# A change to a kernel

A Trainium2 kernel in raw Bass. Each change is traced through the code before it is run; then its result is given, and at the end why.

## The inputs

From the reference program:

~~~python
D_MODEL = 1024
BATCH = 1
SEQ = 256
DEPTH = 1
HEAD_DIM = 64
N_HEADS_A = D_MODEL // (2 * HEAD_DIM)
N_HEADS_B = D_MODEL // (2 * HEAD_DIM)
WIDTH_A = N_HEADS_A * HEAD_DIM
WIDTH_B = N_HEADS_B * HEAD_DIM
MIX_WIDTH = WIDTH_A + WIDTH_B
N_IDX_HEADS = 8
IDX_DIM = 64
TOPK_MAX = 256
D_FF = 2816
N_BUCKETS = 32
MAX_DISTANCE = 128
SPARSE_BLOCK = 32
SB_BLOCK = 128
N_SUBLAYERS = 3
N_MOD = 3 * N_SUBLAYERS
EPS = 1e-6
IN_SIZES = [WIDTH_A, WIDTH_A, WIDTH_A, N_IDX_HEADS * IDX_DIM, IDX_DIM, N_IDX_HEADS,
            WIDTH_B, WIDTH_B, WIDTH_B]
IN_COLS = sum(IN_SIZES)
IN_SPLITS = list(np.cumsum(IN_SIZES)[:-1])
FOURIER_GROUPS = 4
FOURIER_WIDTH = D_MODEL // 2
FOURIER_GROUP_DIM = FOURIER_WIDTH // FOURIER_GROUPS
MLA_HEADS = 8
QK_NOPE_DIM = 64
QK_ROPE_DIM = 32
V_HEAD_DIM = (D_MODEL // 2) // MLA_HEADS
Q_LORA_RANK = 384
KV_LORA_RANK = 256
Q_BLOCK = 128
ROPE_THETA = 10000.0
NORM_EPS = 1e-6
N_ADA = 9
SPLIT_1 = FOURIER_WIDTH
SPLIT_2 = SPLIT_1 + Q_LORA_RANK
def setup_inputs(seed=0):
    out = dict(first_inputs(seed))
    for name, value in second_inputs(seed + 1).items():
        if name != "x":
            out[name + "_2"] = value
    return out
def setup_inputs(seed=0):
    import zlib
    import numpy as np
    out = dict(_drawn_inputs(seed))
    spreads = {}
    factors = {'g_out_a': 5.218,
     'g_out_b': 5.179,
     'ada_b_2': 4.914,
     'ffn1_norm_2': 8.0,
     'mix_norm_2': 8.0,
     'q_norm_2': 8.0,
     'w_q_up_2': 8.0,
     'kv_norm_2': 8.0,
     'w_kv_up_2': 3.713,
     'w_mla_out_2': 3.765,
     'ffn2_norm_2': 55.033,
     'final_norm_2': 8.753}
    for name, (base, spread) in spreads.items():
        noise = np.random.default_rng([zlib.crc32(name.encode()), seed]).standard_normal(out[name].shape)
        drawn = base * np.exp(spread * noise) if base else spread * noise
        out[name] = __import__('jax').numpy.asarray(drawn.astype(out[name].dtype))
    for name, factor in factors.items():
        out[name] = (out[name] * factor).astype(out[name].dtype)
    return out
~~~

## The kernel

This version passes the check below. Parts that the changes do not touch are left out, as marked.

~~~python
import itertools
from contextlib import ExitStack
import concourse.bass as bass
from concourse import mybir
F32 = mybir.dt.float32
F32R = mybir.dt.float32r
I32 = mybir.dt.int32
ALU = mybir.AluOpType
ACT = mybir.ActivationFunctionType
AX = mybir.AxisListType
P = 128
D = 1024
S = 256
T = S // P
KD = D // P
# ... lines 16 to 19 left out
PIECE = 2048
# ... lines 21 to 24 left out
CAUSAL = 384
# ... lines 26 to 40 left out
def program(nc, a, out):
    ctx = ExitStack()
    with ctx:
# ... lines 44 to 50 left out
        nT = sb("nT", [P, KD, S])
        assert nc.sbuf_base == nT_at + 4 * KD * S
        nT_both = sb("nT_both", [P, KD, 2, S], F32R)
        nT_hi, nT_lo = nT_both[:, :, 0, :], nT_both[:, :, 1, :]
# ... lines 55 to 67 left out
        def view(name, base, at, k):
            return nc.alloc_sbuf_tensor_at(name, [P, k, S], F32R, offset=base + 4 * at).ap()
# ... lines 70 to 77 left out
        mod_col = sb("mod_col", [P, 6, 2, KD])
        c_in = sb("c_in", [P, 2, KD])
        c_act = sb("c_act", [P, 2, KD])
# ... lines 81 to 88 left out
        ps = ctx.enter_context(nc.psum_tensor("ps", [P, 8, NB], F32))
        toe_dram = nc.dram_tensor("toe_scratch", [P * CAUSAL], F32, kind="Internal").ap()
        gate_dram = nc.dram_tensor("gate_scratch", [6, D], F32, kind="Internal").ap()
        def carve(at, *shape):
# ... lines 93 to 95 left out
            assert at + n <= ARENA, (at, shape)
            v = arena[:, at:at + n]
# ... lines 98 to 171 left out
        first_loaded = [sem(f"first_loaded{i}") for i in range(KD)]
# ... lines 173 to 186 left out
        n_tr = sem("n_tr")
        n_ready = sem("n_ready")
        n_act = sem("n_act")
        h_half = sem("h_half")
        n_hi = sem("n_hi")
        n_lo = sem("n_lo")
# ... lines 193 to 272 left out
        def fold_bank(group):
            if group in FOLDS[:3]:
                return (1, 4, 5)[FOLDS.index(group)]
# ... lines 276 to 281 left out
        def folded_to(group):
            i = FOLDS.index(group)
# ... lines 284 to 292 left out
        ORDER2 = ["uf 0", "uf 1", "q 0", "q 1", "kv 0", "kv 1", "g0 0", "g0 1", "kv_up", "g1 0", "q_up 0", "q_up 1", "g1 1",
                  "g2 0", "g2 1", "g3 0", "g3 1", "fourier 0", "mla 0", "fourier 1", "mla 1",
                  "out 0 0", "out 0 1", "out 1 0", "out 1 1"]
        SLOTS2 = [SLOT_E, SLOT_B] + [(SLOT_A, SLOT_D, SLOT_B)[i % 3] for i in range(19)] + [SLOT_B, SLOT_D, SLOT_A, SLOT_B]
        AFTER = {"F0": "M1", "M1": "F1", "F1": "F2", "F2": "M2", "M2": "F3", "F3": "end"}
        POST = {"F0": 0, "M1": 1, "F1": 2}
        RMS = [f"F0 {t}" for t in range(T)]
        for stage, after in AFTER.items():
            if stage == "M1":
                RMS += ["index keys", "M1 out b", "M1 out a"]
            if stage == "M2":
                RMS += ["q latent", "kv latent"]
# ... lines 305 to 311 stand in the diff
        TRB = {"F0": 0, "M1": 8, "O1": 16, "F1": 20, "F2": 28, "M2": 36, "O2": 44, "F3": 48}
# ... lines 313 to 331 stand in the diff
            return 1 + t if f == "F0" else T + 4 * (NORM[f] - 1) + 2 * t + 2
        def raw(s, n=PIECE):
            return e_raw[:, 0:n] if s == SLOT_E else w_raw[:, s, 0:n]
        def hi(s, n=PIECE):
            return e_hi[:, 0:n] if s == SLOT_E else w_hi[:, s, 0:n]
        def lo(s, n=PIECE):
            return e_lo[:, 0:n] if s == SLOT_E else w_lo[:, s, 0:n]
        def norm_bank(f, t, pair):
            if f == "F0":
                return 4 + t + 2 * (pair // 2)
            if f in ("F1", "F3"):
                return ((4, 5, 6, 7), (2, 3, 4, 5))[t][pair]
            return ((4, 5, 2, 3), (6, 7, 4, 5))[t][pair]
        def norm_at(f, t, pair, i):
            at = (2 * (pair % 2) if f == "F0" else 0) + i
            return ps[:, norm_bank(f, t, pair), at * P:(at + 1) * P]
        def wait(e, s, v):
            if not (isinstance(v, int) and v <= 0):
                e.wait_ge(s, v)
        def gate_up(f, half, c):
            first = isinstance(c, int) and c == 0
            if half:
                if first:
                    return FIRST_B[f], B0[f] if FIRST_B[f] == SLOT_B else D0[f]
                return SLOT_B, c + (B0[f] if FIRST_B[f] == SLOT_B else B0[f] - 1)
            if first:
                return SLOT_E, E0[f]
            return SLOT_A, c + (A0[f] - 1)
        def wide(f, c):
# ... lines 361 to 365 left out
        def wide_at(f, c):
            return c + (NC - 2) * (FFN.index(f) - 1)
# ... lines 368 to 373 left out
        def piece2(name):
            i = ORDER2.index(name)
# ... lines 376 to 380 left out
        def seq1(what):
            i = SEQ1.index(what)
# ... lines 383 to 402 left out
        def rms_ready(e, name):
            e.wait_ge(rms_done, RMS.index(name) + 1)
# ... lines 405 to 407 left out
        def probs_ready(e, h):
            if h in PT_DVE:
                e.wait_ge(pT_dve, PT_DVE.index(h) + 1)
            else:
                e.wait_ge(pT_out, [g for g in range(H) if g not in PT_DVE].index(h) + 1)
# ... lines 413 to 419 left out
        def _(sp):
# ... lines 421 to 435 left out
            def load_gu(f, half, c):
# ... lines 437 to 440 left out
                for g, w in enumerate((wg, wu)):
# ... lines 442 to 451 left out
            def load_ada(f, half, j):
# ... lines 453 to 455 left out
                src = w.rearrange("(p j) n -> p j n", j=KD)
# ... lines 457 to 460 left out
            def ffn_loads(f, next_e, next_b):
                if f == "F0":
                    sp.wait_ge(first_sum, KD + len(ON_DVE[1]))
                    sp.wait_ge(fold_mm, FOLDS.index("rows 1") + 1)
# ... lines 465 to 485 left out
                with sp.Fori(3 if f == "F0" else 2, KD + 1) as c:
# ... lines 487 to 497 left out
                for i, (_, b, _, post, _) in enumerate(gates[f]):
# ... lines 499 to 507 left out
            src = w1.rearrange("(p j) n -> p j n", j=KD)
            def load_first(half, j):
                dst = first_at[half][j].rearrange("p (m n) -> p m n", n=NB)
                cols = src[:, j, 0:2 * D].rearrange("p (m n) -> p m n", n=D)[:, :, half * NB:(half + 1) * NB]
                sp.dma_start(dst, cols).then_inc(first_loaded[j], 16)
# ... lines 513 to 516 left out
            for j in range(4, KD):
# ... lines 518 to 521 left out
            for j in range(KD):
# ... lines 523 to 527 left out
            sp.wait_ge(first_sum, KD + 2)
# ... lines 529 to 534 left out
            def load2(name):
# ... lines 536 to 540 left out
                what, *at = name.split()
                h = int(at[0])
# ... lines 543 to 548 left out
                elif what == "out":
                    load_k4(s, use, w_out2, 4 * h, int(at[1]) * NB, NB)
# ... lines 551 to 554 left out
            dst = raw(ki_piece[0], KD * 72).rearrange("p (k n) -> p k n", n=72)
            load(*ki_piece, [(dst[:, 4 * j:4 * j + 4], w_in[:, 4 * j:4 * j + 4, 2048:2120]) for j in range(2)])
            for i in range(1, len(GROUPS1)):
                for half in (1, 0):
                    group1(i, half)
                if i == KI + 1:
                    sp.wait_ge(n_lo, TRB["M1"] + 2 * PAIRS)
# ... lines 562 to 593 left out
        def _(pool):
# ... lines 595 to 631 left out
            rms("index keys", stat[:, 14:16], stat[:, 12:14], ki_sq, 1)
# ... lines 633 to 671 left out
        def _(act):
            copy = lambda o, i: act.activation(o, i, ACT.Copy)
            def split_hi(s, use, n=PIECE):
                act.wait_ge(raw_loaded[s], use * 32 + 32)
                wait(act, w_used[s], use)
                copy(hi(s, n), raw(s, n)).then_inc(hi_ready[s], 1)
            def norm_square(f, t):
                if f == "F0":
                    act.wait_ge(x_loaded, 16 * T)
                    act.activation(y_row[:, t, :], x_res[:, t, :], ACT.Square, scale=D ** -0.5, accum_out=stat[:, t:t + 1]).then_inc(sq_done, 1)
                    return
                for n in range(2):
                    act.wait_ge(h_done if n else h_half, 2 * NORM[f] - 1 + t)
                    cols = slice(n * NB, (n + 1) * NB)
                    act.activation(y_row[:, t, cols], x_res[:, t, cols], ACT.Square, scale=D ** -0.5,
                                   accum_out=stat[:, 2 * n + t:2 * n + t + 1]).then_inc(sq_done, 1)
# ... lines 688 to 696 stand in the diff
                    cols_ready(act, f, t, j)
                    copy(nT_hi[:, 2 * j:2 * j + 2, cols], nT[:, 2 * j:2 * j + 2, cols]).then_inc(n_hi, 1)
            def output_squares(stage, t):
                for n in range(2):
                    output_ready(act, stage, t, n)
                    act.activation(y_row[:, t, n * NB:(n + 1) * NB], ps[:, output_at(stage, t) + n, :], ACT.Square, scale=D ** -0.5,
                                   accum_out=stat[:, 56 + 2 * t + n:57 + 2 * t + n]).then_inc(fsq_done, 1)
            def boundary(stage, then=lambda: None):
                f = AFTER[stage]
                if stage in POST:
                    output_squares(stage, 0)
                norm_square(f, 0)
# ... lines 709 to 726 left out
            def body(f, c, extra=None):
                i = FFN.index(f) * NC
                split_hi(*down_piece(f, c - 1))
                if isinstance(c, int) and c == 1:
                    act.wait_ge(row_tr, FFN.index(f) + 1)
# ... lines 732 to 754 left out
            def row_silu_out(f):
                i = FFN.index(f)
                act.wait_ge(row_mm, STAGES.index(f) + 1)
# ... lines 758 to 760 left out
            def ffn(f, next_e=None, next_b=None, n=PIECE):
# ... lines 762 to 770 left out
                act.wait_ge(h_ready, NC * (FFN.index(f) + 1))
                for j in range(2):
                    copy(nT_hi[:, j, :], h_act[:, j, :]).then_inc(ht_hi, 1)
                if next_b:
                    split_hi(*next_b, n)
            def load_c(i):
                act.dma_start(c_in[:, i, :], a[("c", "c_2")[i]].rearrange("a (p j) -> (a p) j", j=KD)).then_inc(c_loaded, 16)
# ... lines 778 to 784 left out
            for blk, rows in enumerate((
                [("b_ada", 72), ("g_pre", 24), ("g_out_a", 4), ("g_out_b", 4)],
                [("ada_b_2", 72), ("ffn1_norm_2", 8), ("mix_norm_2", 8), ("ffn2_norm_2", 8), ("q_norm_2", 3), ("kv_norm_2", 2)],
            )):
                at = 0
                for name, n in rows:
                    v = a[name]
                    v = v.rearrange("a b n -> (a b n)") if len(v.shape) == 3 else v.rearrange("a n -> (a n)")
                    act.dma_start(vec_rows[at:at + n, blk, :], v.rearrange("(r q) -> r q", q=P)).then_inc(small_loaded, 16)
                    at += n
# ... lines 795 to 820 left out
            def row_group(g, i):
                used(act, piece1(0 if g else 1, g))
                for t in range(T):
                    copy(v_row[:, i, t, :], ps[:, 2 * (g % 2) + t, :]).then_inc(grp_out, 1)
# ... lines 825 to 829 left out
            split_hi(*ki_piece, KD * 72)
            split_hi(*piece1(1, 1))
            row_group(0, 1)
# ... lines 833 to 855 left out
            for half in range(2):
                heads = slice(HALF * half, HALF * half + HALF)
# ... lines 858 to 865 left out
            for h in range(H):
                if h == 4:
                    split_hi(*out1[1, 1])
                for t in range(T):
                    act.wait_ge(lmax_ready, h + 1)
                    cols = slice(0, S) if t else slice(S, CAUSAL)
                    act.activation(u_sb[:, h, cols], u_sb[:, h, cols], ACT.Exp,
                                   bias=stat[:, 16 + 2 * h + t:17 + 2 * h + t],
                                   accum_out=trig[:, 0, t, h:h + 1]).then_inc(p_exp, 1)
            row_group(6, 0)
            def ob_hi(j):
                act.wait_ge(n_ready, n_base("O1") + 2 * j + 2)
                copy(nT_hi[:, 4 + 2 * j:6 + 2 * j, :], ob_T[:, 2 * j:2 * j + 2, :]).then_inc(n_hi, 1)
            for h in range(H):
                if h == H - 1:
                    ob_hi(0)
                if h in PT_DVE:
                    out_square(1, 0, PT_DVE.index(h), ob_out)
# ... lines 884 to 890 left out
            for j in range(2):
                act.wait_ge(n_ready, n_base("O1") + 2 * j + 6)
                copy(nT_hi[:, 2 * j:2 * j + 2, :], nT[:, 2 * j:2 * j + 2, :]).then_inc(n_hi, 1)
# ... lines 894 to 914 left out
            def lat_squares(at, n, junk, first):
                act.wait_ge(grp_out, 14 + (4 if first else 6))
                for t in range(T):
                    wait(act, lat_sq, t if first else T + t)
                    act.activation(x_junk(junk)[:, 0:n], lat[:, t, at:at + n], ACT.Square, scale=n ** -0.5,
# ... lines 920 to 983 left out
            def y_hi(j):
                act.wait_ge(n_ready, n_base("O2") + 2 * j + 2)
                copy(nT_hi[:, 2 * j:2 * j + 2, :], nT[:, 2 * j:2 * j + 2, :]).then_inc(n_hi, 1)
# ... lines 987 to 1000 left out
        def _(dve):
            steps = [0]
            def link(ins):
                steps[0] += 1
                ins.then_inc(dve_step, 1)
                dve.wait_ge(dve_step, steps[0])
            def split_lo(s, use, n=PIECE):
                dve.wait_ge(hi_ready[s], use + 1)
                dve.tensor_tensor(lo(s, n), raw(s, n), hi(s, n).bitcast(F32), ALU.subtract).then_inc(lo_ready[s], 1)
            def norm_row(f, t):
                rms_ready(dve, f"{f} {t}")
                for cols in ((slice(0, 2 * P), slice(2 * P, D)) if t == 0 else (slice(0, NB), slice(NB, D))):
                    dve.tensor_scalar(y_row[:, t, cols], x_res[:, t, cols], stat[:, 8 + t:9 + t], None, ALU.mult).then_inc(y_ready, 1)
            def norm_cols(f, t, pair):
# ... lines 1015 to 1020 stand in the diff
            def norm_lo(f, t, pair):
                k, c = slice(2 * pair, 2 * pair + 2), slice(t * P, (t + 1) * P)
                dve.wait_ge(n_hi, pair_count(f, t, pair))
                dve.tensor_tensor(nT_lo[:, k, c], nT[:, k, c], nT_hi[:, k, c].bitcast(F32), ALU.subtract).then_inc(n_lo, 1)
            def fold(acc, at, dst):
                return dve.tensor_reduce(dst, acc[:, at:at + D].rearrange("p (r q) -> p r q", q=Q), AX.X, ALU.add,
                                         apply_transpose=True)
            def fold_all(group):
                f = group.split()[0]
                for half in range(len(ada_steps[f])):
                    dve.wait_ge(ada_done[half], n_ada[f] + KD)
                for i, (at, *_) in enumerate(fold_cols.get(group, [])):
                    last = fold(acc_flat, at, folds[:, i, :])
# ... lines 1034 to 1036 left out
            def mods_out(f):
                dve.wait_ge(fold_mm, FOLDS.index(f) + 1)
                for i, (_, blk, m, r) in enumerate(fold_cols.get(f, [])):
                    kind = 1 if m % 3 == 0 else 0
                    for a in range(P // Q):
                        rows = slice(a * Q, (a + 1) * Q)
                        last = dve.tensor_tensor(mod_col[rows, r, kind, :], ps[rows, fold_bank(f), i * Q + a:(i + 1) * Q:P // Q],
                                                 vec_col[rows, blk, KD * m:KD * m + KD], ALU.add)
                    link(last)
                    if not kind:
                        g = gain_at.get(r, (0, 72))
                        link(dve.scalar_tensor_tensor(mod_col[:, r, 0, :], mod_col[:, r, 0, :], 1.0,
                                                      vec_col[:, g[0], g[1]:g[1] + KD], ALU.add, ALU.mult))
            def gate_out(group, i):
# ... lines 1051 to 1053 left out
                dve.wait_ge(fold_mm, FOLDS.index(group) + 1)
# ... lines 1055 to 1078 left out
            def body(f, c, mods=False, hook=None, extra=None):
                i = FFN.index(f) * NC
# ... lines 1081 to 1115 left out
            def row_h(f):
                i = FFN.index(f)
# ... lines 1118 to 1122 left out
            def ffn(f, next_e=None):
# ... lines 1124 to 1133 left out
                with dve.Fori(3 if f == "F0" else 2, KD + 1) as c:
# ... lines 1135 to 1137 left out
                for j in range(2):
                    dve.wait_ge(ht_hi, NC + h_parts(f) + j)
                    dve.tensor_tensor(nT_lo[:, j, :], h_act[:, j, :], nT_hi[:, j, :].bitcast(F32), ALU.subtract).then_inc(ht_lo, 1)
            def gated(stage, t, n):
# ... lines 1142 to 1145 left out
                if n == 0 and t == 0:
                    dve.wait_ge(gate_loaded[gate_uses[stage][0]], 16 * gate_uses[stage][1])
                cols = slice(n * NB, (n + 1) * NB)
                return dve.tensor_tensor(y_row[:, t, cols], ps[:, output_at(stage, t) + n, :], gate[:, gate_uses[stage][0], cols], ALU.mult)
            def updated(stage, t, n):
                v = slice(n * NB, (n + 1) * NB)
                if stage in POST:
                    ins = dve.scalar_tensor_tensor(x_res[:, t, v], y_row[:, t, v], stat[:, 10 + t:11 + t], x_res[:, t, v],
                                                   ALU.mult, ALU.add)
                else:
                    ins = dve.tensor_tensor(x_res[:, t, v], x_res[:, t, v], y_row[:, t, v], ALU.add)
                ins.then_inc(h_done if n else h_half, 1)
# ... lines 1158 to 1174 stand in the diff
                    split_lo(*next_b)
                residual(stage, 0)
                if next_b and stage not in POST:
                    split_lo(*next_b)
                if f == "end":
                    dve.wait_ge(last_loaded, 16)
                    dve.wait_ge(h_done, 2 * NORM[f] - 1)
                    dve.tensor_tensor(gained_x(0, 0, D), x_res[:, 0, :], last_gain, ALU.mult).then_inc(gained, 1)
                    n0, n1 = slice(0, NB), slice(NB, D)
                    link(gated(stage, 1, 0))
                    updated(stage, 1, 0)
                    dve.wait_ge(h_half, 2 * NORM[f])
                    dve.tensor_tensor(gained_x(1, 0, NB), x_res[:, 1, n0], last_gain[:, n0], ALU.mult).then_inc(gained, 1)
                    link(gated(stage, 1, 1))
                    updated(stage, 1, 1)
                    dve.wait_ge(h_done, 2 * NORM[f])
                    dve.wait_ge(pool_step, 2 + len(RMS))
                    dve.tensor_tensor_reduce(out=y_row[:, 1, n1], in0=x_res[:, 1, n1], in1=x_res[:, 1, n1], op0=ALU.mult, op1=ALU.add,
                                             scale=1.0 / D, scalar=stat[:, 1:2], accum_out=stat[:, 5:6]).then_inc(sq_done, 1)
                    rms_ready(dve, "end 1")
                    dve.scalar_tensor_tensor(y_row[:, 1, n1], x_res[:, 1, n1], stat[:, 9:10], last_gain[:, n1],
# ... lines 1196 to 1201 stand in the diff
                norm_cols(f, 0, 3)
                norm_lo(f, 0, 2)
                norm_row(f, 1)
                norm_lo(f, 0, 3)
                norm_lo(f, 1, 0)
                for pair in range(1, PAIRS):
                    norm_cols(f, 1, pair)
                    if pair > 1:
                        norm_lo(f, 1, pair - 1)
                norm_lo(f, 1, PAIRS - 1)
            def vectors():
                dve.wait_ge(vec_tr, 1)
# ... lines 1214 to 1224 left out
            def first_rows(half, js):
                for j in js:
                    dve.wait_ge(first_loaded[j], 16 * (half + 1))
                    row, c = first_at[half][j], c_act[:, 0, j:j + 1]
                    if j == 0:
                        dve.tensor_scalar(first_sums, row, c, None, ALU.mult).then_inc(first_sum, 1)
                        continue
                    dve.wait_ge(first_sum, KD * half + ON_DVE[half].index(j))
                    dve.scalar_tensor_tensor(first_sums, row, c, first_sums, ALU.mult, ALU.add).then_inc(first_sum, 1)
            def first_fold(half):
                dve.wait_ge(first_sum, KD * half + len(ON_DVE[half]))
                dve.tensor_reduce(folds[:, half, :], first_sums.rearrange("p (r q) -> p r q", q=Q), AX.X, ALU.add,
                                  apply_transpose=True).then_inc(folded, 1)
            def first_folded(half):
                k = slice(4 * half, 4 * half + 4)
                group = f"first {half}"
                dve.wait_ge(fold_mm, FOLDS.index(group) + 1)
                for g in range(P // Q):
                    rows = slice(g * Q, (g + 1) * Q)
                    last = dve.tensor_tensor(mod_col[rows, 0, 1::-1, k],
                                             ps[rows, fold_bank(group), g:Q:P // Q].rearrange("p (m k) -> p m k", k=4),
                                             vec_col[rows, 0, 0:2 * KD].rearrange("p (m k) -> p m k", k=KD)[:, :, k], ALU.add)
                link(last)
            def first_out(half):
                k = slice(4 * half, 4 * half + 4)
                if half:
                    link(dve.tensor_tensor(mod_col[:, 0, 1::-1, k], mod_col[:, 0, 1::-1, k],
                                           ps[:, fold_bank("rows 1"), 0:KD].rearrange("p (m k) -> p m k", k=4), ALU.add))
# ... lines 1253 to 1257 left out
            first_rows(0, range(6, KD))
# ... lines 1259 to 1275 left out
            for pair in (2, 3):
                norm_lo("F0", 0, pair)
                norm_cols("F0", 1, pair)
# ... lines 1279 to 1283 left out
            split_lo(*ki_piece, KD * 72)
# ... lines 1285 to 1295 left out
            rms_ready(dve, "index keys")
# ... lines 1297 to 1308 left out
            for h in range(H):
                dve.wait_ge(idx_relu, h + 1)
                for t in (1, 0):
                    cols = slice(0, S) if t else slice(S, CAUSAL)
                    w = wi[:, t * H + h:t * H + h + 1]
                    if h == 0:
                        dve.tensor_scalar(score[:, cols], relu[:, 0, cols], w, None, ALU.mult).then_inc(idx_acc, 1)
                    else:
                        dve.wait_ge(idx_acc, 2 * h)
                        dve.scalar_tensor_tensor(score[:, cols], relu[:, h % 4, cols], w, score[:, cols],
                                                 ALU.mult, ALU.add).then_inc(idx_acc, 1)
            def topk(first, last):
                for r in range(first, last):
                    for t in (1, 0):
                        cols = slice(0, S) if t else slice(S, CAUSAL)
                        src = score if r == 0 else work
                        dve.max(stat[:, 48 + 8 * t:56 + 8 * t], src[:, cols]).then_inc(top_found, 1)
                    for t in (1, 0):
                        cols = slice(0, S) if t else slice(S, CAUSAL)
                        src = score if r == 0 else work
                        dve.wait_ge(top_found, 2 * r + 2 - t)
                        dve.match_replace(out=work[:, cols], in_to_replace=stat[:, 48 + 8 * t:56 + 8 * t],
                                          in_values=src[:, cols], imm_value=DONE).then_inc(top_taken, 1)
# ... lines 1332 to 1346 left out
            for cols, src in ((slice(0, S), bias[:, :, :]), (slice(S, CAUSAL), bias[:, :, P:S])):
                w = work[:, cols]
                n = w.shape[1]
                link(dve.tensor_tensor(u_sb[:, :, cols], src, w.rearrange("p (o n) -> p o n", o=1).broadcast_to([P, H, n]), ALU.add))
            split_lo(*piece1(0, 5))
            dve.wait_ge(z_out, H)
            for half in range(2):
                heads = slice(HALF * half, HALF * half + HALF)
# ... lines 1355 to 1363 left out
            for h in range(H):
# ... lines 1365 to 1368 left out
                for t in range(T):
                    cols = slice(0, S) if t else slice(S, CAUSAL)
                    m = stat[:, 16 + 2 * h + t:17 + 2 * h + t]
                    link(dve.tensor_reduce(m, u_sb[:, h, cols], AX.X, ALU.max, negate=True))
# ... lines 1373 to 1387 left out
            def out_half(first_bank, first_k, j0, o_T):
                for j in range(2):
                    dve.wait_ge(n_tr, TRB["O1"] + j0 + j + 1)
                    for i in range(2):
                        k = 2 * j + i
                        dve.tensor_scalar(o_T[:, k, :], ps[:, first_bank + j, i * S:(i + 1) * S],
                                          vec_col[:, 0, 96 + first_k + k:97 + first_k + k], None, ALU.mult).then_inc(n_ready, 1)
            def out_lo(first_k, j0, o_T):
                for j in range(2):
                    dve.wait_ge(n_hi, TRB["O1"] + j0 + j + 1)
                    k = slice(first_k + 2 * j, first_k + 2 * j + 2)
                    dve.tensor_tensor(nT_lo[:, k, :], o_T[:, 2 * j:2 * j + 2, :], nT_hi[:, k, :].bitcast(F32),
                                      ALU.subtract).then_inc(n_lo, 1)
# ... lines 1401 to 1426 left out
            def lat_scaled(at, n, col):
                for t in range(T):
                    dve.tensor_scalar(lat[:, t, at:at + n], lat[:, t, at:at + n], stat[:, col + t:col + t + 1], None, ALU.mult)\
# ... lines 1430 to 1573 left out
            def y_out(j):
                dve.wait_ge(n_tr, TRB["O2"] + j + 1)
                for i in range(2):
                    dve.tensor_copy(nT[:, 2 * j + i, :], ps[:, 6 + j % 2, i * S:(i + 1) * S]).then_inc(n_ready, 1)
            def y_lo(j):
                dve.wait_ge(n_hi, TRB["O2"] + j + 1)
                k = slice(2 * j, 2 * j + 2)
                dve.tensor_tensor(nT_lo[:, k, :], nT[:, k, :], nT_hi[:, k, :].bitcast(F32), ALU.subtract).then_inc(n_lo, 1)
# ... lines 1582 to 1599 left out
        def _(pe):
            def mm3(o, xh, xl, wh, wl, start, stop):
                pe.matmul(o, xh, wh, start=start, stop=False, skip_group_check=True)
                pe.matmul(o, xh, wl, start=False, stop=False, skip_group_check=True)
                return pe.matmul(o, xl, wh, start=False, stop=stop, skip_group_check=True)
            def weights(s, use):
                pe.wait_ge(lo_ready[s], use + 1)
            def norm_transposes(f, t, pairs=range(PAIRS)):
                for pair in pairs:
# ... lines 1609 to 1620 left out
            def norm_waits(first_norm, tiles, kk):
                if first_norm is not None and kk % 2 == 0:
                    pe.wait_ge(n_lo, pair_count(first_norm, max(tiles), kk // 2))
            def row_group(s, out_banks, n, first_norm=None, k_at=None, nk=4, x=None, start=None, stop=None, tiles=range(T), ks=None):
                for k in ks or range(nk):
                    kk = k_at + k
                    norm_waits(first_norm, tiles, kk)
                    for t in tiles:
                        xh, xl = x or (nT_hi, nT_lo)
                        last = mm3(out_banks[t], xh[:, kk, t * P:(t + 1) * P], xl[:, kk, t * P:(t + 1) * P],
                                   hi(s)[:, k * n:(k + 1) * n], lo(s)[:, k * n:(k + 1) * n],
                                   start=(k == 0 and bool(start)), stop=(k == nk - 1 and bool(stop)))
                return last
            def col_group(s, half, bank, first_norm=None, first_half=0, mid=None, mid_at=1, each=None):
                for k in range(4):
                    kk = 4 * half + k
                    if mid and k == mid_at:
                        mid()
                    norm_waits(first_norm, range(T), kk)
                    for i in range(4):
                        o = ps[:, bank + i // 2, (i % 2) * S:(i % 2 + 1) * S]
                        cols = slice(k * NB + i * P, k * NB + (i + 1) * P)
                        pe.matmul(o, hi(s)[:, cols], nT_hi[:, kk, :], start=(half == first_half and k == 0 and i % 2 == 0),
                                  stop=False, skip_group_check=True)
                        pe.matmul(o, hi(s)[:, cols], nT_lo[:, kk, :], start=False, stop=False, skip_group_check=True)
                        last = pe.matmul(o, lo(s)[:, cols], nT_hi[:, kk, :], start=False,
                                         stop=(half != first_half and k == 3), skip_group_check=True)
# ... lines 1648 to 1650 left out
            def gate_up_half(f, half, c, mid=None, each=None):
# ... lines 1652 to 1656 left out
                for blocks in ((range(2), range(2, 4)) if half else (range(4),)):
                    for k, i in itertools.product(range(4), blocks):
                        cols = slice(k * NB + i * P, k * NB + (i + 1) * P)
                        pe.matmul(ps[:, i, :], hi(s)[:, cols], nT_both[:, 4 * half + k].rearrange("p a n -> p (a n)"),
                                  start=(half == 0 and k == 0), stop=False, skip_group_check=True)
                    for k in range(4):
                        kk = 4 * half + k
                        for i in blocks:
                            cols = slice(k * NB + i * P, k * NB + (i + 1) * P)
                            last = pe.matmul(ps[:, i, 0:S], lo(s)[:, cols], nT_hi[:, kk, :], start=False, stop=(kk == KD - 1),
                                             skip_group_check=True)
                    if half and blocks[0] == 0:
                        last.then_inc(gate_mm, 1)
                last.then_inc(w_used[s], 1)
            def down_tile(s, xh, xl, t, j, n, start, stop):
                return mm3(ps[:, 4 + 2 * t + n, :], xh[:, j, t * P:(t + 1) * P], xl[:, j, t * P:(t + 1) * P],
                           hi(s)[:, j * D + n * NB:j * D + (n + 1) * NB], lo(s)[:, j * D + n * NB:j * D + (n + 1) * NB],
                           start=start, stop=stop)
            def body(f, c, mid=None, first=None):
                i = FFN.index(f) * NC
                if not (isinstance(c, int) and c <= 1):
                    pe.wait_ge(h_ready, c + i)
                elif wide(f, c):
                    pe.wait_ge(row_silu, 2 * FFN.index(f) + 2)
# ... lines 1681 to 1689 left out
            def downs(f, c):
                i = FFN.index(f) * NC
# ... lines 1692 to 1700 left out
            def last_downs(f):
                i = FFN.index(f) * NC
                (s0, use0), (s1, use1) = down_piece(f, NC - 2), down_piece(f, NC - 1)
                for t in range(T):
# ... lines 1705 to 1715 left out
                    for n in range(2):
                        for j in range(2):
                            if t == 0 and n == 0:
                                pe.wait_ge(ht_lo, NC + h_parts(f) + j)
                            last = down_tile(s1, nT_hi, nT_lo, t, j, n, False, j == 1)
                        last.then_inc(w_used[s1] if t and n else out_bank, 1)
            def last_tile(pieces):
                for n in range(2):
                    for (s, use), (xh, xl), is_last in zip(pieces, ((hT_hi, hT_lo), (nT_hi, nT_lo)), (False, True)):
                        weights(s, use)
                        for j in range(2):
                            last = down_tile(s, xh, xl, 1, j, n, False, is_last and j == 1)
                        if n:
                            last.then_inc(w_used[s], 1)
                    if n == 0:
                        last.then_inc(out_bank, 1)
            def keep_busy(bank, n):
# ... lines 1733 to 1738 stand in the diff
                        if f == "F1":
# ... lines 1740 to 1746 stand in the diff
                        if t:
# ... lines 1748 to 1757 stand in the diff
                pe.wait_ge(h_ready, NC * FFN.index(f) + 1)
                for j in range(2):
                    for t in range(T):
                        last = pe.transpose(ps[:, turned_bank(f), j * S + t * P:j * S + (t + 1) * P], h_act[:, t, j * P:(j + 1) * P], ident[:])
                last.then_inc(row_tr, 1)
            def sum_folds(f):
                pe.wait_ge(folded, folded_to(f))
                n = len(fold_cols.get(f, []))
                if n:
                    last = pe.matmul(ps[:, fold_bank(f), 0:n * Q], pick,
                                     folds[:, 0:n, :].rearrange("p n r -> p (n r)"), start=True, stop=True)
# ... lines 1769 to 1775 left out
            def first_row_sums():
                for j in ON_PE:
                    pe.wait_ge(first_loaded[j], 32)
                    for k in range(KD):
                        last = pe.matmul(ps[:, fold_bank("rows 1"), k:k + 1], first_at[1][j][:, k * P:(k + 1) * P],
                                         c_act[:, 0, j:j + 1], start=(j == ON_PE[0] and k == 0), stop=(j == ON_PE[-1]),
                                         skip_group_check=True)
                        if j == ON_PE[-1] and k == KD - 1:
# ... lines 1784 to 1787 left out
            def opening():
                o = [ps[:, t, :] for t in range(T)]
                row_sums = first_row_sums()
                for half in range(2):
                    s, use = gate_up("F0", half, 0)
                    weights(s, use)
                    for t in range(T):
                        for k in range(4):
                            last = row_group(s, o, NB, "F0", 4 * half, start=(half == 0), stop=(half == 1), tiles=(t,), ks=[k])
# ... lines 1797 to 1844 left out
            def value_half(g, half):
                s, use = piece1(half, g)
                weights(s, use)
                row_group(s, [ps[:, 2 * (g % 2) + t, :] for t in range(T)], NB, None, 4 * half,
# ... lines 1849 to 1853 left out
            for k in range(KD):
                wh, wl = [v[:, k * 72:(k + 1) * 72] for v in (hi(ki_piece[0]), lo(ki_piece[0]))]
                last = mm3(ps[0:72, 4, 0:S], wh, wl, nT_hi[:, k, :], nT_lo[:, k, :], start=(k == 0), stop=(k == KD - 1))
# ... lines 1857 to 1874 left out
            for h in range(H):
# ... lines 1876 to 1879 left out
                pe.matmul(ps[:, 4 + h % 4, 0:S], q[:, P:S], k, start=True, stop=True, skip_group_check=True)
                pe.matmul(ps[:, 4 + h % 4, S:CAUSAL], q[:, 0:P], k[:, 0:P], start=True, stop=True,
                          skip_group_check=True).then_inc(idx_mm, 1)
# ... lines 1883 to 1889 left out
            for h in range(H):
# ... lines 1891 to 1895 left out
                pe.matmul(ps[:, 4 + h % 4, 0:S], k[:, 0:P], q, start=True, stop=True, skip_group_check=True)
                pe.matmul(ps[:, 4 + h % 4, S:CAUSAL], k[:, P:S], q[:, P:S], start=True, stop=True,
                          skip_group_check=True).then_inc(z_mm, 1)
# ... lines 1899 to 1902 left out
            for h in range(H):
# ... lines 1904 to 1910 left out
                pe.matmul(b[:, 0:CAUSAL], tri[:], e_sb[:, h, :], start=True, stop=False, skip_group_check=True)
                pe.matmul(b[:, P:S], ones[:], e_sb[:, h, S:CAUSAL], start=False, stop=True,
                          skip_group_check=True).then_inc(r_mm, 1)
            def logits(heads):
                for h in heads:
# ... lines 1916 to 1920 left out
                    pe.matmul(ps[:, 4 + h % 4, 0:S], q[:, P:S], k, start=True, stop=True, skip_group_check=True)
                    pe.matmul(ps[:, 4 + h % 4, S:CAUSAL], q[:, 0:P], k[:, 0:P], start=True, stop=True,
                              skip_group_check=True).then_inc(l_mm, 1)
# ... lines 1924 to 1930 left out
            for h in range(H):
                v = [v_row[:, 1, s, h * DH:(h + 1) * DH] for s in range(2)]
                o = [ps[:, 2 + t, h * DH:(h + 1) * DH] for t in range(T)]
                pe.matmul(o[0], z_sb[:, h, 0:P], v[0], start=True, stop=True, skip_group_check=True)
                pe.matmul(o[1], z_sb[:, h, P:S], v[0], start=True, stop=False, skip_group_check=True)
                last = pe.matmul(o[1], z_sb[:, h, S:CAUSAL], v[1], start=False, stop=True, skip_group_check=True)
# ... lines 1937 to 1945 left out
            def probs_times_v(h):
# ... lines 1947 to 1949 left out
                pe.matmul(o[1], e_sb[:, h, 0:P], v[0], start=True, stop=False, skip_group_check=True)
                pe.matmul(o[1], e_sb[:, h, P:S], v[1], start=False, stop=True, skip_group_check=True)
                return pe.matmul(o[0], e_sb[:, h, S:CAUSAL], v[0], start=True, stop=True, skip_group_check=True)
# ... lines 1953 to 1970 left out
            for j in range(2):
                pe.wait_ge(n_lo, TRB["O1"] + j + 1)
                last = row_group(s0, banks[0], NB, None, 4, start=True, ks=range(2 * j, 2 * j + 2))
# ... lines 1974 to 1977 left out
            row_group(s1, banks[1], NB, None, 4, start=True).then_inc(w_used[s1], 1)
            pe.wait_ge(n_lo, TRB["O1"] + 4)
            for t in range(T):
                for n, (s, use) in enumerate((out1[0, 0], out1[0, 1])):
                    weights(s, use)
                    row_group(s, banks[n], NB, None, 0, stop=True, tiles=(t,)).then_inc(w_used[s] if t else out_bank, 1)
            ffn("F1")
            ffn("F2")
            def half2(name, n, banks, first_norm=None):
# ... lines 1987 to 1989 left out
                row_group(s, [ps[:, b, 0:n] for b in banks], n, first_norm, 4 * h, start=(h == 0), stop=(h == 1))\
# ... lines 1991 to 2009 left out
            for g in range(4):
                for k in range(2):
                    last = pe.matmul(ps[:, g // 2, (g % 2) * S:(g % 2 + 1) * S], uf[:, k, g * P:(g + 1) * P], dft[:, k, :],
                                     start=(k == 0), stop=(k == 1), skip_group_check=True)
# ... lines 2014 to 2020 left out
            for t in range(T):
                for n in range(2):
                    for k in range(2):
                        s = kv_up[0]
                        cols = slice(k * D + n * NB, k * D + (n + 1) * NB)
                        last = mm3(ps[:, 4 + 2 * t + n, :], hT_hi[:, k, t * P:(t + 1) * P], hT_lo[:, k, t * P:(t + 1) * P],
                                   hi(s)[:, cols], lo(s)[:, cols], start=(k == 0), stop=(k == 1))
# ... lines 2028 to 2031 left out
            for n in range(2):
                s, use = piece2(f"q_up {n}")
                weights(s, use)
                row_group(s, [ps[:, 4 + 2 * t + n, 0:QL] for t in range(T)], QL, None, 0, nk=3, x=(xq_hi, xq_lo),
# ... lines 2036 to 2038 left out
            for g in range(4):
                o = ps[:, 4 + g // 2, (g % 2) * S:(g % 2 + 1) * S]
                pe.matmul(o[:, 0:COS], dftd[:, 0, :], cu[:, g, 0:COS], start=True, stop=True, skip_group_check=True)
                last = pe.matmul(o[:, COS:S], dftd[:, 1, :], cu[:, g, COS:S], start=True, stop=True, skip_group_check=True)
# ... lines 2043 to 2065 left out
            def scores(h):
                if h >= 3:
                    pe.wait_ge(s_exp, 2 * (h - 2))
                for t in range(T):
                    last = pe.matmul(ps[:, 4 + h % 3, t * S:(t + 1) * S], qT[0:QH, h, t * P:(t + 1) * P], kT[0:QH, h, :],
                                     start=True, stop=True, skip_group_check=True)
                last.then_inc(s_mm, 1)
            def weighted(pair):
                pe.wait_ge(sT_out, 2 * pair + 2)
                for k in range(2):
                    for j in range(2):
                        h = 2 * pair + j
                        last = pe.matmul(heads_T[j * DH:(j + 1) * DH, pair, :], kv_row[:, k, h * P + QK:(h + 1) * P],
                                         probT[:, h % 4, k * S:(k + 1) * S], start=(k == 0), stop=(k == 1), skip_group_check=True)
                last.then_inc(om_mm, 1)
            def gate_rows(k):
                s, use = piece2("g3 1")
                weights(s, use)
                last = row_group(s, [ps[:, b, :] for b in (0, 1)], NB, None, 4, stop=True, ks=(k,))
                if k == 3:
                    last.then_inc(w_used[s], 1)
            def linear2(name, banks, x, ks=range(4)):
                s, use = piece2(name)
                weights(s, use)
                last = row_group(s, [ps[:, b, :] for b in banks], NB, None, 0, x=x, start=True, stop=True, ks=ks)
                if 3 in ks:
# ... lines 2092 to 2096 left out
            for h in range(H):
                if h in (1, 3, 6):
                    gate_rows((1, 3, 6).index(h) + 1)
# ... lines 2100 to 2120 left out
            def y_transposes(half):
                pe.wait_ge(yb_out, half + 1)
                for j in range(2):
                    for i in range(2):
                        k = 4 * half + 2 * j + i
                        if half:
                            pe.wait_ge(n_ready, n_base("O2") + 2 * j + 2)
# ... lines 2128 to 2135 left out
            pe.wait_ge(n_lo, TRB["O2"] + 2)
            for n in range(2):
                s, use = piece2(f"out 0 {n}")
                weights(s, use)
                row_group(s, banks[n], NB, None, 0, start=True).then_inc(w_used[s], 1)
                if n == 0:
                    y_transposes(1)
            pe.wait_ge(n_lo, TRB["O2"] + 4)
            for t in range(T):
                for n in range(2):
                    s, use = piece2(f"out 1 {n}")
                    weights(s, use)
                    row_group(s, banks[n], NB, None, 4, stop=True, tiles=(t,)).then_inc(w_used[s] if t else out_bank, 1)
# ... lines 2149 to 2187 left out
~~~

## The check

Each version is built for the chip and then run in the instruction-level simulator with its race detector on. The run must end, and the outputs must be finite and agree with the reference within bounds. A version can fail by a data race, a semaphore race, a deadlock, NaN or inf, wrong values, a read of memory that it has not written, or a refusal by the build. The simulator fills memory that was never written with NaN and refuses most reads of bytes that still belong to an earlier tile.

## Change 1, to the kernel above

~~~diff
--- before.py
+++ after.py
@@ -305,7 +305,7 @@
             for t in range(T):
                 RMS += [f"post {stage} {t}"] * (stage in POST) + [f"{after} {t}"]
         PAIRS = KD // 2
-        ON_ACT = [(0, 0), (0, 1), (1, 0)]
+        ON_ACT = [(0, 0, 0), (0, 1, 0), (0, 1, 1), (1, 0, 0), (1, 0, 1)]
         ALL_PAIRS = [(t, p) for t in range(T) for p in range(PAIRS)]
         HALF_PAIRS = [(t, 2 * half + p) for half in range(2) for t in range(T) for p in range(2)]
         NORMS = ["F0", "M1", "O1", "F1", "F2", "M2", "O2", "F3"]
@@ -313,19 +313,26 @@
         def pairs_of(f):
             return HALF_PAIRS if f == "F0" else ALL_PAIRS
         def on_act(f):
-            return HALF_PAIRS[:6] if f == "F0" else ([] if f in ("O1", "O2") else ON_ACT)
+            if f == "F0":
+                return [(t, pair, i) for t, pair in HALF_PAIRS[:6] for i in range(2)]
+            return [] if f in ("O1", "O2") else ON_ACT
+        def on_dve(f):
+            if f in ("O1", "O2"):
+                return [(j, i) for j in range(4) for i in range(2)]
+            return [(t, pair, i) for t, pair in pairs_of(f) for i in range(2) if (t, pair, i) not in on_act(f)]
         def pair_count(f, t, pair):
             return TRB[f] + pairs_of(f).index((t, pair)) + 1
         def acts_to(f):
             return sum(len(on_act(g)) for g in NORMS[:NORMS.index(f)])
         def n_base(f):
-            return 2 * (TRB[f] - acts_to(f))
+            return sum(len(on_dve(g)) for g in NORMS[:NORMS.index(f)])
         def cols_ready(e, f, t, pair):
-            if (t, pair) in on_act(f):
-                e.wait_ge(n_act, 2 * (acts_to(f) + on_act(f).index((t, pair)) + 1))
-                return
-            left = [at for at in pairs_of(f) if at not in on_act(f)]
-            e.wait_ge(n_ready, n_base(f) + 2 * (left.index((t, pair)) + 1))
+            by_act = [j for j, at in enumerate(on_act(f)) if at[:2] == (t, pair)]
+            by_dve = [j for j, at in enumerate(on_dve(f)) if at[:2] == (t, pair)]
+            if by_act:
+                e.wait_ge(n_act, acts_to(f) + by_act[-1] + 1)
+            if by_dve:
+                e.wait_ge(n_ready, n_base(f) + by_dve[-1] + 1)
         def h_parts(f):
             return (NC + 1) * FFN.index(f)
         def squares(f, t):
@@ -688,9 +695,10 @@
             def norm_hi(f, t, pairs):
                 for j in pairs:
                     cols = slice(t * P, (t + 1) * P)
-                    if (t, j) in on_act(f):
+                    mine = [i for i in range(2) if (t, j, i) in on_act(f)]
+                    if mine:
                         act.wait_ge(n_tr, pair_count(f, t, j))
-                        for i in range(2):
+                        for i in mine:
                             k = 2 * j + i
                             act.activation(nT[:, k, cols], norm_at(f, t, j, i), ACT.Identity,
                                            scale=mod_col[:, NORM[f], 0, k:k + 1], bias=mod_col[:, NORM[f], 1, k:k + 1]).then_inc(n_act, 1)
@@ -1015,6 +1023,8 @@
                 cols = mod_col[:, NORM[f]]
                 dve.wait_ge(n_tr, pair_count(f, t, pair))
                 for i in range(2):
+                    if (t, pair, i) in on_act(f):
+                        continue
                     k = 2 * pair + i
                     dve.tensor_scalar(nT[:, k, t * P:(t + 1) * P], norm_at(f, t, pair, i),
                                       cols[:, 0, k:k + 1], cols[:, 1, k:k + 1], ALU.mult, ALU.add).then_inc(n_ready, 1)
@@ -1158,17 +1168,17 @@
             def residual(stage, t, between=lambda: None):
                 if stage in POST:
                     gated(stage, t, 0)
+                    between()
                     link(gated(stage, t, 1))
-                    between()
                     rms_ready(dve, f"post {stage} {t}")
                     for n in range(2):
                         updated(stage, t, n)
                     return
                 for n in range(2):
                     link(gated(stage, t, n))
-                    if n:
+                    updated(stage, t, n)
+                    if n == 0:
                         between()
-                    updated(stage, t, n)
             def boundary(stage, next_b=None):
                 f = AFTER[stage]
                 if next_b and stage in POST:
@@ -1196,6 +1206,7 @@
                                              ALU.mult, ALU.mult).then_inc(y_ready, 1)
                     return
                 norm_row(f, 0)
+                norm_cols(f, 0, 0)
                 residual(stage, 1, lambda: norm_lo(f, 0, 0))
                 norm_lo(f, 0, 1)
                 norm_cols(f, 0, 2)
@@ -1733,6 +1744,17 @@
                 for _ in range(n):
                     pe.matmul(ps[:, bank, :], hT_hi[:, 0, 0:P], hT_hi[:].rearrange("p j n -> p (j n)"), start=True, stop=True,
                               skip_group_check=True)
+            def first_tile(f, s, o, n, half, pairs):
+                for pair in pairs:
+                    blocks = [(2 * pair + i, slice((2 * pair + i - 4 * half) * n, (2 * pair + i - 4 * half + 1) * n)) for i in range(2)]
+                    pe.wait_ge(n_hi, pair_count(f, 0, pair))
+                    for kk, cols in blocks:
+                        pe.matmul(o, nT_hi[:, kk, 0:P], hi(s)[:, cols], start=(kk == 0), stop=False, skip_group_check=True)
+                        pe.matmul(o, nT_hi[:, kk, 0:P], lo(s)[:, cols], start=False, stop=False, skip_group_check=True)
+                    pe.wait_ge(n_lo, pair_count(f, 0, pair))
+                    for kk, cols in blocks:
+                        last = pe.matmul(o, nT_lo[:, kk, 0:P], hi(s)[:, cols], start=False, stop=(kk == KD - 1), skip_group_check=True)
+                return last
             def first_rows(f, pieces, n, banks):
                 for t in range(T):
                     if t == 0:
@@ -1740,7 +1762,7 @@
                             keep_busy(0, 3)
                         norm_transposes(f, t)
                         if f != "F0":
-                            keep_busy(1, 4)
+                            keep_busy(1, 1)
                     for half, (s, use) in enumerate(pieces):
                         weights(s, use)
                         o = [ps[:, b, 0:n] for b in banks]
@@ -1748,10 +1770,9 @@
                             row_group(s, o, n, f, 4 * half, start=(half == 0), stop=(half == 1), tiles=(t,)).then_inc(w_used[s], 1)
                             continue
                         if half:
-                            row_group(s, o, n, f, 4, tiles=(t,), ks=range(2))
+                            first_tile(f, s, o[0], n, 1, [2])
                             norm_transposes(f, 1)
-                        last = row_group(s, o, n, f, 4 * half, start=(half == 0), stop=(half == 1), tiles=(t,),
-                                         ks=range(2 if half else 0, 4))
+                        last = first_tile(f, s, o[0], n, half, [3] if half else [0, 1])
                     if t == 0:
                         last.then_inc(row_mm, 1)
             def row_transposes(f):
~~~

### Trace

1. Hunks in order.
- ON_ACT becomes (t, pair, i) units; norms other than F0, O1, O2 give ACT five blocks. `on_dve`, `acts_to`, `n_base`, `cols_ready` count units of n_act and n_ready.
- `norm_hi`: ACT scales only its own i, from the PSUM norm bank to nT.
- `norm_cols`: DVE skips ACT's units.
- `residual`: `between()` moves ahead of the second `gated`.
- `boundary`: `norm_cols(f, 0, 0)` is added after `norm_row(f, 0)`.
- PE: `first_tile` is new, waiting on n_hi and n_lo separately. `keep_busy(1, 4)` becomes 1. Tile 0 of `first_rows` uses `first_tile`.

2. Are the counts consistent? F0: `HALF_PAIRS[:6]` gives 12 ACT units, leaving 4 for DVE, so `n_base("M1")` = 4; the old value was 2*(8-6) = 4. M1: ACT has (0,0,0), (0,1,0), (0,1,1), (1,0,0), (1,0,1). DVE has (0,0,1), (0,2,x), (0,3,x), (1,1,x), (1,2,x), (1,3,x), which is 11. `n_base("O1")` = 15. O1 contributes 8, matching the 4 pairs between TRB 16 and 20 and the printed waits up to `n_base("O1") + 2 * j + 6` = base+8 at j=1. F1 then has base 23, F2 34, M2 45, O2 56, F3 64. n_act: `acts_to("M1")` = 12, O1 17, F1 17, F2 22, M2 27, F3 32. DVE's trips in M1 are norm_cols(0,0), one increment to 5, then (0,2) to 7, (0,3) to 9, and (1,1..3) to 15. The order equals the list order. Unseen direct callers of `acts_to` cannot be checked.

3. `cols_ready(act, "M1", 0, 0)` waits n_act 13 and n_ready 5. Pair (0,1) waits n_act 15 only. Pair (0,2) waits n_ready 7; pair (1,0) waits n_act 17. ACT copies both blocks of nT only after its own k=0 and DVE's k=1 have completed. `norm_lo(f,0,0)` then waits n_hi = pair_count, which follows both waits. n_hi and n_lo still rise once per pair.

4. Could ACT and DVE wait for each other? ACT's n_hi for (0,0) now needs DVE's `norm_cols(f,0,0)`. That needs n_tr of pair 0, which needs `y_ready` from `norm_row(f,0)`, issued just before on DVE. Before the change `between()` already waited n_hi for (0,0) ahead of `updated(stage,1,1)`, or ahead of both updates in POST. Thus ACT's path to that copy, and PE's, could not need those updates. Neither order lets h_half or h_done fire later relative to `between()`: non-POST updates half 0 first in both, half 1 after in both. What is newly delayed is `gated(1,1)` behind `between()`, and both `gated` calls of tile 1 behind norm_cols(0,0). Pair 0 transposes use bank 4. For F2 that bank held tile 0's first output, which `residual(stage, 0)` has consumed; tile 1's FFN outputs are in banks 6 and 7. For F1 and F3 the placement is in `output_at`, left out, as is the body of `norm_transposes`. The printed bank tables put tile 1 of F1 first in banks 2 and 3, consistent with outputs there and not in bank 4. ACT's `output_squares` needs PE's output, not `gated`. No cycle appears in printed lines.

5. Residual's data. POST: `gated(1,0)` writes y_row[:,1,0:512] unlinked, then norm_lo touches only nT buffers, then `link(gated(1,1))` waits on a later completion on the same FIFO before `updated` reads both. Non-POST: `link(gated(1,0))`, `updated(1,0)`, then the second half, on disjoint columns. After h_half, ACT's square may overwrite y_row[:,1,0:512], already read by `updated`. `gated(1,1)` writes the other half. `mod_col` is only read.

6. Is the new DVE write of nT[:,1,0:128] safe? The latest earlier readers are ACT's hi copies, each counted in n_hi, and DVE's own subtractions. PE readers precede the transpose on PE, and n_tr follows it. ACT's copy of blocks 0 and 1 is behind n_ready. The race does not arise.

7. `first_tile`, half 0, pairs 0 and 1: kk 0..3, cols kk*n; start only at kk=0. Half 1, pair 2: kk 4,5, cols 0..2n; pair 3: kk 6,7, cols 2n..4n, stop at kk=7. Each block gets hi·hi, hi·lo and lo·hi, so the sum keeps its three terms. `weights(s, use)` precedes, covering hi(s) and lo(s). The nT_hi reads follow n_hi, the nT_lo reads follow n_lo. Tile 0 never incremented w_used; row_mm still comes from `last`. Only `o[0]` is needed. Operand types, SBUF to PSUM, are those of mm3.

8. Could tile 1's transposes overwrite a norm bank still being read by DVE or ACT? F1 tile 1 pair 2 goes to bank 4, as does M1's. Before `norm_transposes(f, 1)` PE has waited n_hi and n_lo for (0,0), (0,1) and (0,2), and n_hi for (0,0) implies both engines' reads are done. y_ready for tile 1 comes from `norm_row(f,1)`, which DVE reaches after norm_lo(0,2). PE has needed only norm_lo(0,2) by then. No deadlock there either.

9. Bank sharing. For M1 `norm_bank(f,0,0)` = 4. ACT's `norm_at(f,0,0,0)` reads bank 4 columns 0:128; DVE's `norm_at(f,0,0,1)` reads columns 128:256. Both wait only on n_tr for pair 0, so nothing orders them. The Trainium skill's PSUM page says two engines in one bank and quadrant collide on silicon, reads against reads included. The bytes are disjoint and both accesses are reads, so no value depends on order. Does the check object by bank? The passing F0 puts pairs 0 and 1 of a tile in one bank through `2 * (pair % 2)`, with a separate n_tr count per pair: ACT waits count 1 before it reads columns 0:256 of bank 4, and PE transposes pair 1 into 256:512. Unless left-out waits order the two, that is already a same-bank overlap in a passing version, of a stronger kind. This is evidence about the detector, not a proof; the silicon hazard stands.

10. `keep_busy(1, 1)` issues fewer dummy matmuls into bank 1. They produce nothing consumed, so only timing moves. The "end" branch returns before the new norm_cols, so no unmatched wait arises.

11. Weighing: counts, ordering and arithmetic close. The riskiest new access is the shared reading of bank 4 by ACT and DVE for pair (0,0). For the data, `cols_ready`, waiting on both n_act and n_ready, closes it; for the bank, no line orders the two reads. The forecast is a pass, with a bank-conflict report the main alternative and a hidden wait in `norm_transposes` a smaller one.

Verdict before the run: it passes the check (chance of passing: 70 in 100).

### Result

The version failed with a data race.

~~~text
PsumBankConflict: PSUM bank conflict (core 0): Activation READ(ps) and the earlier DVE READ(ps) both use PSUM bank 4, partitions 0-31, and nothing orders them: the earlier instruction is DVE instruction #140 and engine Activation is only synchronized with DVE instructions through #138.
Prior Instruction I-2037 : DVE TensorScalarPtr wait:S[n_tr]>=9 out=[dt.float32@nT_set+256:[[2048, 128], [1, 128]]] in=[dt.float32@ps_set+2176:[[4096, 128], [1, 128]], dt.float32@mod_col_set+17:[[96, 128], [1, 1]], dt.float32@mod_col_set+25:[[96, 128], [1, 1]]] op0=AluOpType.mult reverse0=False op1=AluOpType.add reverse1=False apply_transpose=False is_tensor_scalar_addr=False is_scalar_tensor_tensor=False is_tensor_tensor_scan=False negate_second_output=False  update:S[n_ready]++1
Current Instruction I-984 : ACT Activation wait:S[n_tr]>=9 out=[dt.float32@nT_set:[[2048, 128], [1, 128]]] in=[dt.float32@ps_set+2048:[[4096, 128], [1, 128]], dt.float32@mod_col_set+24:[[96, 128], [1, 1]], dt.float32@mod_col_set+16:[[96, 128], [1, 1]], 0] func=ActivationFunctionType.Identity  update:S[n_act]++1
~~~

## Trying a fix

Step 9 found it: n_tr 9 is M1's pair (0,0), and ps_set+2048 and +2176 are bank 4, read by I-984 (ACT) and I-2037 (DVE, #140). ACT is synchronized only through DVE #138. Its activation must follow DVE's n_ready increment, already awaited before the copy.

~~~diff
--- before.py
+++ after.py
@@ -699,4 +699,6 @@
                     if mine:
                         act.wait_ge(n_tr, pair_count(f, t, j))
+                        if len(mine) == 1:
+                            act.wait_ge(n_ready, n_base(f) + on_dve(f).index((t, j, 1 - mine[0])) + 1)
                         for i in mine:
                             k = 2 * j + i
~~~

For M1 the wait is n_ready 5, DVE's read of block 1, so both bank reads are ordered; the same branch covers F1, F2, M2 and F3. `cols_ready` already required that count before ACT's copy, and DVE's `norm_cols(f, 0, 0)` needs no n_act increment of this pair, so no cycle is added. What remains is a second conflict hidden by the first, likely around the reordered `gated` calls or left-out transpose waits. Chance of passing: 84 in 100.

The patched version passed the check.

The run confirms that waiting for DVE's increment closes the conflict and that the added wait causes no deadlock; it does not show behaviour on hardware, as the patched version was not run on a chip. The patch cures the fault. It gives up the overlap of ACT's and DVE's scaling within pair (0,0), while keeping the five-unit split. The left-out transpose waits, named as a risk, remain unseen. The try's "must follow" is too strict: either order of the two reads would keep them apart, and the patch chose DVE first.

## Why change 1 failed

The rule comes from the message and from the Trainium skill's PSUM page: two engines that access one bank and quadrant at the same time collide, even when both read disjoint columns, so an order between the accesses is needed. Before the change `ON_ACT` held whole pairs, so a single engine scaled both blocks of a pair.

The fault is not only the simulator's: when two such reads overlap in time, that page reports `PSUM_COLLISION`, status 1004 and mostly wrong data for the colliding readers. This kernel was not run on a chip.

The trace in hindsight. Step 9 found the exact pair, bank and missing order, then talked itself out of it. It called F0's sharing "a same-bank overlap in a passing version, of a stronger kind", which holds only if no left-out wait orders the two accesses, and treated that as evidence that the check ignores banks.

The printed code shows no split between readers in F0. `HALF_PAIRS[:6]` gives ACT both pairs in banks 4, 5 and 6, and leaves DVE both pairs in bank 7. Each of these banks therefore had one scaling engine per use.

Step 6 closed with "The race does not arise", which the message does not contradict for nT, but it did not look at the PSUM operand of the same instruction, where the fault was. Step 11 then ranked a certain lack of order below a guess about the detector. It counted `cols_ready` as closing the data side, which holds for nT; that wait stood after ACT's read, so it could not order the two bank reads, and the patched version puts a wait on the same count ahead of ACT's read. The counts in steps 2, 3 and 7 hold on recount.

To carry over. When a change lets two engines access one PSUM bank and quadrant, look for a wait, or a chain of waits, that puts one access after the other has completed; disjoint columns, read-only access and a joint wait after both do not order them.
